# A change to a kernel

A Trainium2 kernel in Tile. Each change is traced through the code before it is run; then its result is given, and at the end why.

## The inputs

From the reference program:

~~~python
D_MODEL = 1024
BATCH = 1
SEQ = 1024
DEPTH = 1
HEAD_DIM = 64
D_MIX = D_MODEL
A_GROUPS = 4
A_WIDTH = A_GROUPS * HEAD_DIM
B_HEADS = 12
B_WIDTH = B_HEADS * HEAD_DIM
CHUNK = 128
DILATED_CONFIGS = ((128, 1), (512, 4), (2048, 16))
NUM_BUCKETS = 32
MAX_DISTANCE = 2048
D_FF = 2816
CONV_WIDTH = 3
IN_COLS = 2 * A_WIDTH + 3 * B_WIDTH
NORM_EPS = 1e-6
NEG_INF = -1e30
kernel_name = "hybrid_gmlp_dilated_attn_convffn"
_first_inputs = setup_inputs
_narrow_inputs = setup_inputs
_drawn_inputs = setup_inputs
def setup_inputs(seed: int = 0) -> dict:
    key = jax.random.key(seed)
    ks = jax.random.split(key, 20)
    f32 = jnp.float32
    def nrm(k, shape, s):
        return jax.random.normal(k, shape, f32) * s
    L = DEPTH
    return {
        "x": jax.random.normal(ks[0], (BATCH, SEQ, D_MODEL), f32),
        "norm_mix_pre": 1.0 + nrm(ks[1], (L, D_MODEL), 0.01),
        "norm_mix_post": 1.0 + nrm(ks[2], (L, D_MODEL), 0.01),
        "norm_ffn_pre": 1.0 + nrm(ks[3], (L, D_MODEL), 0.01),
        "norm_ffn_post": 1.0 + nrm(ks[4], (L, D_MODEL), 0.01),
        "w_in": nrm(ks[5], (L, D_MODEL, IN_COLS), D_MODEL ** -0.5),
        "ln_v_gain": 1.0 + nrm(ks[6], (L, A_GROUPS, HEAD_DIM), 0.01),
        "ln_v_bias": nrm(ks[7], (L, A_GROUPS, HEAD_DIM), 0.01),
        "spatial_w": nrm(ks[8], (L, A_GROUPS, CHUNK, CHUNK), CHUNK ** -0.5),
        "spatial_b": 1.0 + nrm(ks[9], (L, A_GROUPS, CHUNK), 0.01),
        "rel_bias": nrm(ks[10], (NUM_BUCKETS, B_HEADS), 0.5),
        "w_out": nrm(ks[11], (L, D_MIX, D_MODEL), D_MIX ** -0.5),
        "w_gate": nrm(ks[12], (L, D_MODEL, D_FF), D_MODEL ** -0.5),
        "w_up": nrm(ks[13], (L, D_MODEL, D_FF), D_MODEL ** -0.5),
        "conv_w": nrm(ks[14], (L, CONV_WIDTH, D_FF), CONV_WIDTH ** -0.5),
        "conv_b": nrm(ks[15], (L, D_FF), 0.01),
        "w_down": nrm(ks[16], (L, D_FF, D_MODEL), D_FF ** -0.5),
    }
def setup_inputs(seed=0):
    import zlib
    import numpy as np
    out = dict(_first_inputs(seed))
    spreads = {}
    factors = {'norm_mix_pre': 4.969,
     'norm_mix_post': 6.789,
     'norm_ffn_pre': 7.203,
     'norm_ffn_post': 8.0,
     'ln_v_gain': 8.0,
     'ln_v_bias': 8.0,
     'spatial_b': 8.0,
     'conv_b': 8.0}
    for name, (base, spread) in spreads.items():
        noise = np.random.default_rng([zlib.crc32(name.encode()), seed]).standard_normal(out[name].shape)
        drawn = base * np.exp(spread * noise) if base else spread * noise
        out[name] = __import__('jax').numpy.asarray(drawn.astype(out[name].dtype))
    for name, factor in factors.items():
        out[name] = (out[name] * factor).astype(out[name].dtype)
    return out
def setup_inputs(seed=0):
    out = dict(_narrow_inputs(seed))
    wider = {'norm_mix_post': 5.05,
     'norm_ffn_pre': 6.21,
     'norm_ffn_post': 8.51,
     'ln_v_gain': 9.23,
     'ln_v_bias': 9.01,
     'spatial_b': 7.09,
     'conv_b': 7.24}
    for name, times in wider.items():
        mean = out[name].mean()
        out[name] = (mean + times * (out[name] - mean)).astype(out[name].dtype)
    return out
def setup_inputs(seed=0):
    import zlib
    import numpy as np
    out = dict(_drawn_inputs(seed))
    spreads = {}
    factors = {}
    for name, (base, spread) in spreads.items():
        noise = np.random.default_rng([zlib.crc32(name.encode()), seed]).standard_normal(out[name].shape)
        drawn = base * np.exp(spread * noise) if base else spread * noise
        out[name] = __import__('jax').numpy.asarray(drawn.astype(out[name].dtype))
    for name, factor in factors.items():
        out[name] = (out[name] * factor).astype(out[name].dtype)
    return out
~~~

## The kernel

This version passes the check below. Parts that the changes do not touch are left out, as marked.

~~~python
import math
from collections import deque
import numpy as np
import concourse.bass as bass
import concourse.tile as tile
from concourse import mybir
from concourse.masks import make_identity
F = mybir.dt.float32
R = mybir.dt.float32r
AF = mybir.ActivationFunctionType
OP = mybir.AluOpType
AX = mybir.AxisListType
ET = mybir.EngineType
T = 1024
D = 1024
NT = T // 128
KT = D // 128
HEADS = 12
DFF = 2816
NF = DFF // 128
NP = NF // 2
EPS = 1e-6
FILL = ((0, 11), (4, 6, 3), (3, 7, 2, 4), (0, 3, 2, 1, 2))
FILL_AT = {0: ((9, 4), (4, 2, 5), (6, 2, 5, 0), (0, 1, 4, 1, 5)),
# ... lines 25 to 27 left out
FILL_FIRST = 4
WQK_HI = 'aa'
WO_HI = 'dadaddda'
WO_LO = 'pppppppd'
WO_AT = {0: (0, 1), 1: (), 2: (2, 3), 3: (4, 5), 4: (6, 7)}
L = 1152
NCOP = 128
NEG = -1e30
def build(tc, x, g1, g2, g3, g4, w_in, ln_g, ln_b, sp_w, sp_b, rel, w_out, w_gate, w_up,
          conv_w, conv_b, w_down, onehot, lnm, out):
    nc = tc.nc
    pe, act, dve, pool, sp = nc.tensor, nc.scalar, nc.vector, nc.gpsimd, nc.sync
    PSUM = bass.MemoryType.PSUM
    ENG = {"a": act, "d": dve, "p": pool}
    def split(hi, lo, src, hi_eng, lo_eng):
        if hi_eng is act:
            act.activation(hi, src, AF.Copy)
        elif hi_eng is pool:
            pool.tensor_scalar(hi, src, 1.0, None, op0=OP.mult)
        else:
            dve.tensor_copy(hi, src)
        lo_eng.tensor_sub(lo, src, hi.bitcast(F))
    def bcast(ap, n):
        return bass.AP(tensor=ap.tensor, offset=ap.offset, ap=[[0, 128], [1, n]])
    cms = {}
    def open_pool(key, **kw):
        cms[key] = tc.tile_pool(name=key, **kw)
        return cms[key].__enter__()
    def close_pool(key):
        cms.pop(key).__exit__(None, None, None)
    with tc.manual_schedule(engines={ET.PE, ET.SP}), \
            tc.tile_pool(name="const", bufs=1) as cp, \
            tc.tile_pool(name="st", bufs=24) as stp, \
            tc.tile_pool(name="dr", bufs=1, space=bass.MemoryType.DRAM) as dr, \
            tc.tile_pool(name="ps", bufs=1, space=PSUM) as ps:
        mp = open_pool("mp", bufs=32, reuse_waits="tile")
        rp = open_pool("rp", bufs=2, reuse_waits="tile")
        def bank(tag, n, nm):
            return ps.tile([128, 512], F, tag=tag, name=nm, bufs=n)
        def bS(nm):
            return bank("S", 3, nm)
        def bP(nm):
            return bank("P", 2, nm)
        def bO(nm):
            return bank("O", 1, nm)
        def bD(nm):
            return bank("D", 2, nm)
        def htile(nm, dt=R):
            return mp.tile([128, 1024], dt, tag="M", name=nm)
        def mtile(nm, dt=F):
            return mp.tile([128, 1024], dt, tag="M", name=nm)
        def raw(nm):
            return rp.tile([128, 1024], F, tag="raw", name=nm)
        def stat(nm, n=1):
            return stp.tile([128, 4], F, tag="st", name=nm)[:, :n]
        ident = cp.tile([128, 128], F, name="ident")
        make_identity(nc, ident)
        half = cp.tile([128, 1], F, name="half")
        pool.memset(half, -0.5)
        rows = raw("rows")
        cols = cp.tile([128, 100], F, name="cols")
        cw0, cb0, cbs, cg3 = 0, 66, 88, 92
        x1d = dr.tile([T, D], F, name="x1d")
        gd = dr.tile([HEADS, L], F, name="gd")
        gcop = dr.tile([HEADS, NCOP, L], F, name="gcop")
        sD = dr.tile([7, 128, NP, 512], F, name="sD")
        def rstd_of(ss, nm, n=1, width=float(D)):
            m = stat(nm + "m", n)
            pool.tensor_scalar(m, ss, 1.0 / width, EPS, op0=OP.mult, op1=OP.add)
            r = stat(nm + "r", n)
            pool.tensor_tensor(r, m, half.to_broadcast([128, n]), op=OP.pow)
            return r
        HM = {}
        def rstd_half(ss, hf, nm):
            m = stat(nm + "m%d" % hf)
            pool.tensor_scalar(m, ss[:, hf:hf + 1], 1.0 / D, HM.pop(nm) if hf else EPS, op0=OP.mult, op1=OP.add)
            if hf == 0:
                HM[nm] = m
                return None
            r = stat(nm + "r")
            pool.tensor_tensor(r, m, half, op=OP.pow)
            return r
        hT = {}
        def hTv(i, k, w):
            return hT[i // 4, k // 2, w][:, k % 2, (i % 4) * 128:(i % 4 + 1) * 128]
        V = {}
        mixT = [None] * KT
        C0 = {"q": 512, "k": 1280, "v": 2048}
        XT, RAW, WT = {}, {}, {}
# ... lines 117 to 119 left out
        def load_x(i):
            xt = sxp.tile([128, D], F, tag="x", name="x%d" % i)
            w = 512 if i == 0 else D
            for c in range(0, D, w):
                sp.dma_start(xt[:, c:c + w], x[i * 128:(i + 1) * 128, c:c + w])
            XT[i] = xt
        def load_w(key, c0, n, kp):
            r = mtile("r%d" % kp) if key == "uv" else raw("w%s%d" % (key, kp))
            v = r[:, :2 * n].rearrange("p (k c) -> p k c", k=2)
            sp.dma_start(v, w_in[kp * 256:(kp + 1) * 256, c0:c0 + n].rearrange("(k p) c -> p k c", p=128))
            RAW[key, kp] = v
        def split_w(key, n, kp, he, le):
            wp, wd = (sbp, 768) if key == "v0" else (sap, 1024)
            h = wp.tile([128, wd], R, tag="w", name="wh%s%d" % (key, kp))
            l = wp.tile([128, wd], R, tag="w", name="wl%s%d" % (key, kp))
            hv = h[:, :2 * n].rearrange("p (k c) -> p k c", k=2)
            lv = l[:, :2 * n].rearrange("p (k c) -> p k c", k=2)
            split(hv, lv, RAW[key, kp], he, le)
            WT[key, kp] = (hv, lv)
# ... lines 139 to 155 left out
        def trans_x(i):
# ... lines 157 to 162 left out
            for q in range(2):
# ... lines 164 to 167 left out
                for j in range(2):
                    pv = p[:, j * 256:(j + 1) * 256].rearrange("p (k c) -> p k c", k=2)
                    hi, lo = hT[i // 4, 2 * q + j, 0][:, :, s], hT[i // 4, 2 * q + j, 1][:, :, s]
                    split(hi, lo, pv, act, dve)
        def proj_a(key, n, i, nm, mid=None):
            p = bD(nm)
            s = slice(i * 128, (i + 1) * 128)
            for k in range(KT):
                if k == (6 if i == 0 else 4) and mid is not None:
                    mid()
                wh, wl = WT[key, k // 2]
                wh, wl = wh[:, k % 2, :], wl[:, k % 2, :]
                pe.matmul(p[:, :n], hTv(i, k, 0), wh, start=k == 0, stop=False)
                pe.matmul(p[:, :n], hTv(i, k, 0), wl, start=False, stop=False)
                pe.matmul(p[:, :n], hTv(i, k, 1), wh, start=False, stop=k == KT - 1)
            return p
# ... lines 184 to 194 left out
        def load_rows():
            sp.dma_start(rows[0:66, 0:128], conv_w.rearrange("k (f p) -> (k f) p", p=128))
            sp.dma_start(rows[66:88, 0:128], conv_b.rearrange("(f p) -> f p", p=128))
            sp.dma_start(rows[88:92, 0:128], sp_b)
            sp.dma_start(rows[92:100, 0:128], g3.rearrange("(k p) -> k p", p=128))
        def trans_rows():
            pr = bP("rowsT")
            pe.transpose(pr[:, :100], rows[:100, :128], ident[:100, :100])
            dve.tensor_copy(cols[:, :100], pr[:, :100])
# ... lines 204 to 206 left out
        U = [mtile("u0"), mtile("u1")]
        VNh = [mtile("vnh0", R), mtile("vnh1", R)]
        VNl = [mtile("vnl0", R), mtile("vnl1", R)]
        def g4v(a):
            return a.rearrange("p (g d) -> p g d", g=4)
        TM, LR = {}, {}
        def uv_a(i, p):
            c = slice((i % 4) * 256, (i % 4 + 1) * 256)
            TM[i] = tm = mtile("tm%d" % i)
            v, vc, sq = tm[:, 0:256], tm[:, 256:512], tm[:, 512:768]
            act.activation(v, p[:, 256:512], AF.Gelu_apprx_tanh)
            act.activation(U[i // 4][:, c], p[:, 0:256], AF.Gelu_apprx_tanh)
            mu = stat("mu%d" % i, 4)
            dve.tensor_reduce(mu, g4v(v), op=OP.add, axis=AX.X)
            mm = stat("mm%d" % i, 4)
            dve.tensor_scalar(mm, mu, 1.0 / 64, None, op0=OP.mult)
            dve.tensor_sub(g4v(vc), g4v(v), mm[:, :, None].to_broadcast([128, 4, 64]))
            pool.tensor_mul(sq, vc, vc)
        def uv_b(i):
            sq = TM[i][:, 512:768]
            s2 = stat("s2%d" % i, 4)
            dve.tensor_reduce(s2, g4v(sq), op=OP.add, axis=AX.X)
            LR[i] = rstd_of(s2, "ln%d" % i, 4, 64.0)
        def uv_c(i):
            vc = TM[i][:, 256:512]
            dve.tensor_mul(g4v(vc), g4v(vc), LR[i][:, :, None].to_broadcast([128, 4, 64]))
            pool.tensor_mul(vc, vc, lnt[:, 0:256])
            pool.tensor_add(vc, vc, lnt[:, 256:512])
        def uv_d(i):
            c = slice((i % 4) * 256, (i % 4 + 1) * 256)
            split(VNh[i // 4][:, c], VNl[i // 4][:, c], TM[i][:, 256:512], act, dve)
        wT = mtile("wT", R)
        def spatial_prep():
            pool.affine_select(out=sprv, in_=sprv, pattern=[[0, 4], [-1, 128]],
                               compare_op=OP.is_ge, fill=0.0, base=0, channel_multiplier=1)
            p = bP("spT")
            for g in range(4):
                pe.transpose(p[:, g * 128:(g + 1) * 128], sprv[:, g, :], ident)
            act.activation(wT[:, 0:512], p, AF.Copy)
            dve.tensor_sub(wT[:, 512:1024], p, wT.bitcast(F)[:, 0:512])
        for i in range(NT):
            if i == 0:
                load_x(2)
                norm_x(1)
            if i + 2 < NT:
                norm_x(i + 2)
            if i + 3 < NT:
                load_x(i + 3)
            if i == 0:
# ... lines 256 to 262 left out
            def mid():
                if i + 1 < NT:
                    trans_x(i + 1)
                if i >= 1:
                    uv_b(i - 1)
                if i >= 2:
                    uv_d(i - 2)
# ... lines 270 to 278 left out
        BB = []
        def bias_load():
            for c in range(3):
                b = mtile("bb%d" % c)
                sp.dma_start(b[0:32, 0:384], onehot[:, c * 384:(c + 1) * 384])
                sp.dma_start(b[0:12, 384:768], lnm[:, c * 384:(c + 1) * 384])
                sp.dma_start(b[0:32, 768:780], rel)
                BB.append(b)
        def bias_mm(c):
            b = BB[c]
            p = bS("bias%d" % c)
            pe.matmul(p[:12, :384], b[0:32, 768:780], b[0:32, 0:384], start=True, stop=True)
            dve.tensor_add(b[0:12, 384:768], p[:12, :384], b[0:12, 384:768])
        def bias_store():
            for c in range(3):
                sp.dma_start(gd[:, c * 384:(c + 1) * 384], BB[c][0:12, 384:768])
        def bias_copies(h):
            sp.dma_start(gcop[h], bass.AP(tensor=gd.tensor, offset=gd.offset + h * L, ap=[[0, NCOP], [1, L]]))
        def v_out(vg, i, p):
            for j in range(3):
                pr_ = 3 * vg + j
                if i % 4 == 0:
                    V[pr_, i // 4] = mtile("V%d_%d" % (pr_, i // 4), R)
                vt = V[pr_, i // 4].rearrange("p (t x c) -> p t x c", t=4, x=4)[:, i % 4]
                src = p[:, j * 128:(j + 1) * 128].rearrange("p (x c) -> p x c", x=2)
                act.activation(vt[:, 0:4:3, :], src, AF.Copy)
                dve.tensor_sub(vt[:, 1:3, :], src, vt.bitcast(F)[:, 0:4:3, :])
        mixT[0] = mtile("mix0")
        mixT[1] = mtile("mix1")
        def zmix(hf):
            for g in range(4):
                p = bP("z%d_%d" % (hf, g))
                gs = slice(g * 64, (g + 1) * 64)
                vh = VNh[hf].rearrange("p (c d) -> p c d", c=4)[:, :, gs]
                vl = VNl[hf].rearrange("p (c d) -> p c d", c=4)[:, :, gs]
                pz = p[:, 0:256].rearrange("p (c d) -> p c d", c=4)
                wh, wl = wT[:, g * 128:(g + 1) * 128], wT[:, 512 + g * 128:512 + (g + 1) * 128]
                pe.matmul(pz, wh, vh, start=True, stop=False)
                pe.matmul(pz, wh, vl, start=False, stop=False)
                pe.matmul(pz, wl, vh, start=False, stop=True)
                u = U[hf].rearrange("p (c d) -> p c d", c=4)[:, :, gs]
                dve.scalar_tensor_tensor(u, pz, cols[:, cbs + g:cbs + g + 1], u, op0=OP.add, op1=OP.mult)
        def amix(hf):
            for m in range(2):
                p = bP("aT%d_%d" % (hf, m))
                for c in range(4):
                    pe.transpose(p[:, c * 128:(c + 1) * 128], U[hf][:, c * 256 + m * 128:c * 256 + (m + 1) * 128], ident)
                act.activation(mixT[m][:, hf * 512:(hf + 1) * 512], p, AF.Copy)
        bias_load()
        for kp in range(4):
            load_w("v1", C0["v"] + 384, 384, kp)
            split_w("v1", 384, kp, act, dve if kp % 2 else pool)
        for i in range(NT):
            p = proj_a("v0", 384, i, "v0_%d" % i)
            v_out(0, i, p)
            if i == 0:
                uv_b(NT - 1)
                uv_d(NT - 2)
            if i == 1:
                uv_c(NT - 1)
            if i == 2:
                uv_d(NT - 1)
            if i in (1, 4):
                zmix(i // 4)
# ... lines 343 to 349 left out
        WQ, QK, BIAS, ROW = {}, {}, {}, {}
        def load_qk(h):
            r = raw("wqk%d" % h)
            rv = r.rearrange("p (k c) -> p k c", k=KT)
            for j, nm in enumerate("qk"):
                c0 = C0[nm] + h * 64
                sp.dma_start(rv[:, :, j * 64:(j + 1) * 64],
                             w_in[:, c0:c0 + 64].rearrange("(k p) c -> p k c", p=128))
            WQ[h] = []
            for s in range(2):
                wh = ap.tile([128, 512], R, tag="wqh", name="wqh%d_%d" % (h, s), bufs=4)
                wl = ap.tile([128, 512], R, tag="wql", name="wql%d_%d" % (h, s), bufs=4)
                split(wh, wl, r[:, s * 512:(s + 1) * 512], ENG[WQK_HI[s]], pool)
                WQ[h].append((wh, wl))
        def load_bias(h):
            b = ap.tile([128, T], F, tag="bias", name="bias%d" % h, bufs=2)
            for a in range(0, 128, NCOP):
                sp.dma_start(b[a:a + NCOP], bass.AP(tensor=gcop.tensor, offset=gcop.offset + h * NCOP * L + 127 - a,
                                                    ap=[[L - 1, NCOP], [1, T]]))
            BIAS[h] = b
        def proj_qk(h):
            st = {}
            def mm(hf, k, j):
                def f():
                    if k == 0 and j == 0:
                        st[hf] = bD("qk%d_%d" % (h, hf))
                    wh, wl = WQ[h][k // 4]
                    c = slice((k % 4) * 128, (k % 4 + 1) * 128)
                    w = wl[:, c] if j == 2 else wh[:, c]
                    m = hT[hf, k // 2, j == 1][:, k % 2, :]
                    pe.matmul(st[hf], w, m, start=k == 0 and j == 0, stop=k == KT - 1 and j == 2)
                    if k == KT - 1 and j == 2:
                        evac(hf)
                return f
            def evac(hf):
                if hf == 0:
                    QK[h] = tuple(ap2.tile([128, T], R, tag="qk", name="%s%d" % (n, h), bufs=4)
                                  for n in ("Q", "Kh", "Kl"))
                q, kh, kl = QK[h]
                p = st[hf]
                s = slice(hf * 512, (hf + 1) * 512)
                act.activation(kh[64:128, s], p[64:128], AF.Copy)
                act.activation(q[0:64, s], p[0:64], AF.Copy, scale=0.125)
                dve.tensor_sub(kl[64:128, s], p[64:128], kh.bitcast(F)[64:128, s])
                dve.scalar_tensor_tensor(q[64:128, s], p[0:64], 0.125, q.bitcast(F)[0:64, s],
                                         op0=OP.mult, op1=OP.subtract)
                sp.dma_start(kh.bitcast(F)[0:64, s], kh.bitcast(F)[64:128, s])
                sp.dma_start(kl.bitcast(F)[0:64, s], kl.bitcast(F)[64:128, s])
            return [mm(hf, k, j) for hf in range(2) for k in range(KT) for j in range(3)]
        fill = deque()
        def pump(n):
            for _ in range(n):
                if fill:
                    fill.popleft()()
        CH = {4: (256, 384), 5: (384, 384), 6: (384, 512), 7: (512, 512)}
        def qk_row(h, b):
            q, kh, kl = QK[h]
            w = 128 * (b + 1)
            t = ap2.tile([128, T], F, tag="row", name="row%d_%d" % (h, b), bufs=4)
            c0 = 0
            nm = 3.0e38
            for n in CH.get(b, (w,)):
                p = bS("s%d_%d_%d" % (h, b, c0))
                qs = q[:, b * 128:(b + 1) * 128]
                pe.matmul(p[:, :n], qs, kh[:, c0:c0 + n], start=True, stop=False)
                pe.matmul(p[:, :n], qs, kl[:, c0:c0 + n], start=False, stop=True)
                nn = stat("nm%d_%d_%d" % (h, b, c0))
                o = 128 * (7 - b) + c0
                dve.tensor_tensor_reduce(t[:, c0:c0 + n], p[:, :n], BIAS[h][:, o:o + n], -1.0, nm,
                                         op0=OP.add, op1=OP.min, accum_out=nn)
                nm = nn
                c0 += n
            z = stat("z%d_%d" % (h, b))
            act.activation(t[:, :w], t[:, :w], AF.Exp, bias=nm, scale=-1.0, accum_out=z)
# ... lines 424 to 427 left out
        def qk_group(h, g):
            qk_row(h, 2 * g)
            qk_row(h, 2 * g + 1)
        def tpv(h, g, nfill):
            pair, odd = divmod(h, 2)
            if h % 2 == 0 and g == 0:
                mixT[2 + pair] = mtile("mix%d" % (2 + pair))
            r0, r1 = ROW.pop((h, 2 * g)), ROW.pop((h, 2 * g + 1))
            PT = {}
            def trans(u):
                p = bP("pt%d_%d_%d" % (h, g, u))
                j = 2 * u
                n = 4 if u < g else 3
                srcs = [(r0, j), (r1, j)] + ([(r0, j + 1), (r1, j + 1)] if u < g else [(r1, j + 1)])
                for a, (r, jj) in enumerate(srcs):
                    pe.transpose(p[:, a * 128:(a + 1) * 128], r[:, jj * 128:(jj + 1) * 128], ident)
                hi = ap.tile([128, 512], R, tag="pth", name="pth%d_%d_%d" % (h, g, u), bufs=3)
                lo = ap.tile([128, 512], R, tag="ptl", name="ptl%d_%d_%d" % (h, g, u), bufs=2)
# ... lines 446 to 453 left out
            def pv(u):
                for x, t in enumerate(PT[u]):
                    for a in range(2):
                        j = 2 * u + a
                        v = V[pair, j // 4].rearrange("p (t c) -> p t c", t=4)[:, j % 4, odd * 128:(odd + 1) * 128]
                        if u == g and a == 1:
                            ov, s = o[:, 128:256], slice(256, 384)
                        else:
                            ov, s = o[:, 0:256], slice(a * 256, (a + 1) * 256)
                        pe.matmul(ov, v, t[:, s], start=j == 0 and x == 0, stop=x == 1 and j == 2 * g + 1,
                                  skip_group_check=True)
            for u in range(g):
                trans(u + 1)
                pump(nfill[2 + u])
                pv(u)
            def last():
                pv(g)
                tmp = ap.tile([128, 256], F, tag="otmp", name="ot%d_%d" % (h, g), bufs=2)
                a, b = (slice(0, 64), slice(64, 128)) if odd == 0 else (slice(64, 128), slice(0, 64))
                act.activation(tmp[a], o[b, :256], AF.Copy)
                dve.tensor_add(mixT[2 + pair][a, g * 256:(g + 1) * 256], o[a, :256], tmp[a])
# ... lines 475 to 477 left out
        load_bias(0)
        for i in range(NT):
            p = proj_a("v1", 384, i, "v1_%d" % i)
            v_out(1, i, p)
# ... lines 482 to 487 left out
        WO, MS = [], {}
        def load_wo(k):
            r = raw("wo%d" % k)
            sp.dma_start(r, w_out[k * 128:(k + 1) * 128, :])
            wh = htile("woh%d" % k)
            wl = htile("wol%d" % k)
            for s in (slice(0, 512), slice(512, 1024)):
                split(wh[:, s], wl[:, s], r[:, s], ENG[WO_HI[k]], ENG[WO_LO[k]])
            WO.append((wh, wl))
        def mix_split(i, mh, ml, ks):
            s = slice(i * 128, (i + 1) * 128)
            for k in ks:
                src = mixT[k][:, s]
                split(mh[:, k], ml[:, k], src, act if k % 2 else dve, pool if k % 2 else dve)
            MS[i] = (mh, ml)
        YP = {}
        def wout_mm(i, ks, get):
            def mm(hf, k, j):
                def f():
                    if k == 0 and j == 0:
                        YP[i, hf] = get("y%d_%d" % (i, hf))
                    m = MS[i][1 if j == 2 else 0][:, k]
                    w = WO[k][1 if j == 1 else 0][:, hf * 512:(hf + 1) * 512]
                    pe.matmul(YP[i, hf], m, w, start=k == 0 and j == 0, stop=k == KT - 1 and j == 2)
                return f
            return [mm(hf, k, j) for k in ks for hf in range(2) for j in range(3)]
# ... lines 514 to 516 left out
        fill.extend(proj_qk(1))
        last_pv = lambda: None
        for h in range(HEADS):
            if h + 1 < HEADS:
# ... lines 521 to 525 left out
            if h == HEADS - 1:
                pump(len(fill))
                fill.extend(wout_mm(0, range(KT - 1), bD))
            for g in range(4):
                if g < 3:
# ... lines 531 to 533 left out
                if h == HEADS - 2:
                    if g == 0:
                        m0 = [mtile("ms0_%d" % s, R).rearrange("p (k c) -> p k c", k=KT) for s in range(2)]
                        mix_split(0, m0[0], m0[1], range(KT - 1))
                    for k in WO_AT[g]:
                        load_wo(k)
# ... lines 540 to 545 left out
                if g == 3 and h == HEADS - 2:
                    pump(len(fill))
                    for k in WO_AT[4]:
                        load_wo(k)
        pump(len(fill))
        last_pv()
        close_pool("ag")
# ... lines 553 to 555 left out
        def btile(nm, dt=F):
            return bp.tile([128, 1024], dt, tag="b", name=nm)
        g2t = btile("g2t")
        XB, YB = {}, {}
        STG = {}
        HS = {}
        TO = (0, 1, 2, 3, 4, 6, 5, 7)
        def mix_tiles(i):
            return [btile("ms%d_%d" % (i, s), R).rearrange("p (k c) -> p k c", k=KT) for s in range(2)]
        def load_xb(i):
            xt = btile("xb%d" % i)
            sp.dma_start(xt, x[i * 128:(i + 1) * 128, :])
            XB[i] = xt
        def wout_end(i):
            y = btile("yb%d" % i)
            YB[i] = y
            pp = [YP[i, 0], YP[i, 1]]
            ss = stat("ssb%d" % i, 2)
            for hf in range(2):
                act.activation(y[:, hf * 512:(hf + 1) * 512], pp[hf], AF.Square, accum_out=ss[:, hf:hf + 1])
                r = rstd_half(ss, hf, "n2_%d" % i)
            for hf in range(2):
                s = slice(hf * 512, (hf + 1) * 512)
                dve.scalar_tensor_tensor(y[:, s], pp[hf], r, g2t[:, s], op0=OP.mult, op1=OP.mult)
            dve.tensor_add(y, y, XB[i])
            hn = XB[i]
            ss3 = stat("ssc%d" % i)
            act.activation(hn, y, AF.Square, accum_out=ss3)
            r3 = rstd_of(ss3, "n3_%d" % i)
            dve.tensor_scalar(hn, y, r3, None, op0=OP.mult)
        def store_x1(i):
            sp.dma_start(x1d[i * 128:(i + 1) * 128, :], YB[i])
        def h2_half(i, q, get):
            if i < 2:
                STG[i, q] = [mtile("stg%d_%d_%d" % (i, q, kp)).rearrange("p (k c) -> p k c", k=2)
                             for kp in range(2)]
            hn = XB[i]
# ... lines 593 to 596 left out
            for kp in range(2):
                for k in range(2):
                    kk = 4 * q + 2 * kp + k
                    act.activation(STG[i % 2, q][kp][:, k, s],
                                   p[:, (2 * kp + k) * 128:(2 * kp + k + 1) * 128],
                                   AF.Copy, scale=cols[:, cg3 + kk:cg3 + kk + 1])
        def h2_trans(i, get):
            for q in range(2):
                h2_half(i, q, get)
        def kv(t):
            return t.rearrange("p (k c) -> p k c", k=2)
        SRC = {}
        def blk(e, q, kp, m0, m1):
            return STG[e, q][kp][:, :, m0 * 128:m1 * 128]
        def hsplit(n, m0, m1):
            for kp in range(2):
                for w in range(2):
                    if (n, w, kp) not in HS:
                        nm = "hs%d_%d_%d" % (n, w, kp)
                        HS[n, w, kp] = kv(rp.tile([128, 1024], R, tag="raw", name=nm) if (n, w) == (3, 1)
                                          else mtile(nm, R))
                h, l = [HS[n, w, kp][:, :, m0 * 128:m1 * 128] for w in range(2)]
                src = SRC[kp] if n == 5 else STG[{1: (0, 0), 2: (0, 1), 4: (1, 1), 6: (0, 0), 7: (1, 0), 3: (0, 1)}[n]][kp]
                split(h, l, src[:, :, m0 * 128:m1 * 128], act, dve)
        def hs_sums(m0, m1):
            s = slice(m0 * 128, m1 * 128)
            for kp in range(2):
                if kp not in SRC:
                    SRC[kp] = kv(raw("hsum%d" % kp))
                a11, a12, a21, a22 = [blk(e, q, kp, m0, m1) for e in range(2) for q in range(2)]
                s1 = SRC[kp][:, :, s]
                dve.tensor_add(s1, a21, a22)
                dve.tensor_sub(a21, a11, a21)
                dve.tensor_sub(a11, s1, a11)
                dve.tensor_sub(a12, a12, a11)
        RW, TW, WT7 = {}, {}, {}
        def load_gu(u):
            nm, p = u
            r = wg.tile([128, KT, 2, 128], F, tag="raw", name="w%s%d" % u)
            sp.dma_start(r, (w_gate if nm == "g" else w_up)[:, p * 256:(p + 1) * 256]
                         .rearrange("(k q) (j c) -> q k j c", q=128, j=2))
            RW[u] = r
        HALF = {}
        def load_half(u):
            HALF[u] = btile("wh%s%d" % u).rearrange("p (k c) -> p k c", k=KT)
            sp.dma_start(HALF[u], (w_gate if u[0] == "g" else w_up)[:, u[1] * 256:u[1] * 256 + 128]
                         .rearrange("(k q) c -> q k c", q=128))
        def wblk(u, l, j):
            if u not in RW:
                return HALF[u][:, 4 * l:4 * l + 4, :]
            return RW[u][:, 4 * l:4 * l + 4, j, :]
        def tw(u, a):
            key = (u, a // 2)
            if key not in TW:
                TW[key] = (btile if u in U[:2] else mtile)("t%s%d_%d" % (u + (a // 2,))).rearrange("p (a k c) -> p a k c", a=2, k=4)
            return TW[key][:, a % 2]
        def tsums(u):
            pool.tensor_sub(tw(u, 0), wblk(u, 0, 1), wblk(u, 0, 0))
            dve.tensor_sub(tw(u, 1), wblk(u, 1, 1), tw(u, 0))
            dve.tensor_sub(tw(u, 2), wblk(u, 1, 1), wblk(u, 0, 1))
            pool.tensor_sub(tw(u, 3), wblk(u, 1, 0), tw(u, 1))
        def wsplit(u, n):
            if (u, 0) not in TW and n in (6, 7, 5, 4):
                tsums(u)
            src = {1: lambda: wblk(u, 0, 0), 2: lambda: wblk(u, 1, 0), 3: lambda: wblk(u, 1, 1),
                   4: lambda: tw(u, 3), 5: lambda: tw(u, 0), 6: lambda: tw(u, 1), 7: lambda: tw(u, 2)}[n]()
            t = mtile("wt%s%d_%d" % (u + (n,)), R)
            hv, lv = [t[:, w * 512:(w + 1) * 512].rearrange("p (k c) -> p k c", k=4) for w in range(2)]
            split(hv, lv, src, act, dve)
            WT7[u, n] = t
        ORDER = (1, 6, 2, 7, 5, 4, 3)
        def col(kk, f):
            return cols[:, cw0 + kk * NF + f:cw0 + kk * NF + f + 1]
        G, C, BK, TMP = {}, {}, {}, {}
        def par(t, e):
            return t.rearrange("p (j e c) -> p j e c", j=4, e=2)[:, :, e, :]
        def v3(a):
            return a.rearrange("p (j c) -> p j c", c=128)
        def temp(u, a):
            if (u, a // 2) not in TMP:
                TMP[u, a // 2] = btile("tmp%s%d_%d" % (u + (a // 2,)))
            return TMP[u, a // 2][:, (a % 2) * 512:(a % 2 + 1) * 512]
        BANKS = {"g": {"A": bS, "B": bS, "C": bS, "E": bO}, "u": {"A": bP, "B": bP, "C": bD, "E": bD}}
        KEY = {1: "A", 2: "A", 6: "B", 7: "B", 5: "C", 3: "C", 4: "E"}
        FIRST, LAST = (1, 6, 5, 4), (2, 7, 3, 4)
        def prod(u, n):
            nm, p = u
            key = KEY[n]
            first, last = n in FIRST, n in LAST
            if first:
                BK[u, key] = BANKS[nm][key]("%s%s%d" % (key, nm, p))
            b = BK[u, key]
            t = WT7.pop((u, n))
            for k in range(4):
                wh, wl = t[:, k * 128:(k + 1) * 128], t[:, 512 + k * 128:512 + (k + 1) * 128]
                hh, hl = [HS[n, w, k // 2][:, k % 2, :] for w in range(2)]
                pe.matmul(b, wh, hh, start=first and k == 0, stop=False, skip_group_check=True)
                pe.matmul(b, wh, hl, start=False, stop=False, skip_group_check=True)
                pe.matmul(b, wl, hh, start=False, stop=last and k == 3, skip_group_check=True)
            DONE.setdefault(u, set()).add(n)
            evac(u, n)
            if n == 7 and 4 in DONE[u]:
                evac(u, 4)
        DONE, CONV, LATE = {}, set(), []
        def gtile(f):
            if f not in G:
                G[f] = btile("G%d" % f)
            return G[f]
        def evac(u, n):
            nm, p = u
            b = BK[u, KEY[n]]
            if n == 1:
                act.activation(temp(u, 0), b, AF.Copy)
                return
            if n in (6, 7):
                dve.tensor_add(temp(u, n - 5), b, temp(u, 0))
                return
            if n == 4 and 7 not in DONE[u]:
                return
            if n == 2 and nm == "u" and p not in CONV:
                LATE.append((u, n))
                return
            j, e = {2: (0, 0), 5: (1, 1), 4: (0, 1), 3: (1, 0)}[n]
            t = {2: None, 5: 2, 4: 2, 3: 1}[n]
            f = 2 * p + j
            if nm == "g":
                o = par(gtile(f), e)
                if t is None:
                    act.activation(o, v3(b), AF.Copy)
                else:
                    dve.tensor_add(o, v3(b), v3(temp(u, t)))
            else:
                o = par(C[f], e)
                if t is None:
                    dve.tensor_mul(o, v3(b), o)
                else:
                    d = {5: 3, 4: 0, 3: 1}[n]
                    dve.tensor_add(temp(u, d), b, temp(u, t))
                    dve.tensor_mul(o, v3(temp(u, d)), o)
        def conv(p):
            for f in (2 * p, 2 * p + 1):
                C[f] = btile("c%d" % f)
                c, g = C[f], G[f]
                act.activation(c, g, AF.Identity, scale=col(2, f), bias=cols[:, cb0 + f:cb0 + f + 1])
                for d in (1, 2):
                    dve.scalar_tensor_tensor(c[:, d:T], g[:, 0:T - d], col(2 - d, f), c[:, d:T],
                                             op0=OP.mult, op1=OP.add)
                act.activation(c, c, AF.Gelu_apprx_tanh)
            CONV.add(p)
            while LATE:
                evac(*LATE.pop())
        def store_c(p):
            c0, c1 = C.pop(2 * p), C.pop(2 * p + 1)
            a11, a21, a12, a22 = [par(c, e) for c in (c0, c1) for e in range(2)]
            def put(n, src):
                (act if p == NP - 1 else sp).dma_start(sD[n - 1, :, p, :].rearrange("p (j c) -> p j c", c=128), src)
            put(1, a11)
            put(2, a12)
            put(4, a22)
            ta, tb = btile("Sa%d" % p), btile("Sb%d" % p)
            s1, s2, s3, s4 = [v3(t[:, a * 512:(a + 1) * 512]) for t in (ta, tb) for a in range(2)]
            pool.tensor_add(s1, a21, a22)
            pool.tensor_sub(s2, s1, a11)
            pool.tensor_sub(s3, a11, a21)
            pool.tensor_sub(s4, a12, s2)
            for n, t in ((5, s1), (6, s2), (7, s3), (3, s4)):
                put(n, t)
        SF, WR, TS, ST, TT_, XL, SS, X, YG = {}, {}, {}, {}, {}, {}, {}, {}, {}
        DORD = (1, 2, 6, 7, 5, 3, 4)
        NL = 5
        STEPS = [(n, p) for n in DORD for p in range(NP)]
        def load_d(n, p, early):
            nm = "sf%d_%d" % (n, p)
            t = mtile(nm)[:, 0:512] if early else qp.tile([128, 512], F, tag="sf", name=nm, bufs=5)
            sp.dma_start(t, sD[n - 1, :, p, :])
            SF[n, p] = t
            if n in (1, 2):
                f = 2 * p + n - 1
                WR[f] = mtile("wd%d" % f)
                sp.dma_start(WR[f], w_down[f * 128:(f + 1) * 128, :])
        def dblk(p, j, h):
            return WR[2 * p + j][:, h * 512:(h + 1) * 512]
        def split_s(n, p):
            ST[n, p] = t = mtile("s%d_%d" % (n, p), R)
            split(t[:, 0:512], t[:, 512:1024], SF.pop((n, p)), act, dve)
        def split_t(n, p):
            t = mtile("t%d_%d" % (n, p), R)
            hi, lo = t[:, 0:512], t[:, 512:1024]
            if n in (5, 7):
                src = qp.tile([128, 512], F, tag="tm", name="tm%d_%d" % (n, p), bufs=2)
# ... lines 787 to 790 left out
            elif n == 5:
                dve.tensor_sub(src, dblk(p, 0, 1), dblk(p, 0, 0))
            else:
                src = TS[p]
            split(hi, lo, src, act, dve)
            TT_[n, p] = t
        def tsum_d(n, p):
            if n == 1:
                TS[p] = qp.tile([128, 512], F, tag="ts", name="ts%d" % p, bufs=NP)
                dve.tensor_sub(TS[p], dblk(p, 0, 1), dblk(p, 0, 0))
            elif n == 2:
                dve.tensor_sub(TS[p], dblk(p, 1, 1), TS[p])
            elif n == 3:
                dve.tensor_sub(TS[p], dblk(p, 1, 0), TS[p])
        SETA, SETB = (bS, bS, bS, bO), (bP, bP, bD, bD)
        DSET = {1: SETA, 2: SETA, 6: SETB, 7: SETB, 5: SETA, 3: SETA, 4: SETB}
        BD = {}
        def mm_d(n, p, m, first, last):
            if first and n in FIRST:
                BD[n, m] = DSET[n][m]("d%d_%d" % (n, m))
            b = BD[n, m]
            st, tt = ST[n, p], TT_[n, p]
            s = slice(m * 128, (m + 1) * 128)
            sh, sl, th, tl = st[:, :512][:, s], st[:, 512:][:, s], tt[:, :512], tt[:, 512:]
            for q, (l, r) in enumerate(((sh, th), (sh, tl), (sl, th))):
                pe.matmul(b, l, r, start=first and n in FIRST and q == 0, stop=last and n in LAST and q == 2,
                          skip_group_check=True)
        def xt(k, m):
            if (k, m) not in X:
                X[k, m] = qp.tile([128, 512], F, tag="x", name="x%s_%d" % (k, m), bufs=16)
            return X[k, m]
        def square(i, hf, y):
            if i not in SS:
                SS[i] = stat("ssd%d" % i, 2)
            jk = mtile("jk%d_%d" % (i, hf))[:, :512]
            act.activation(jk, y, AF.Square, accum_out=SS[i][:, hf:hf + 1])
        def gain(hf, y):
            pool.tensor_mul(y, y, YG["g4"][:, hf * 512:(hf + 1) * 512])
        def rstd_d(i):
            m = stat("n4m%d" % i, 1)
            pool.tensor_tensor(m, SS[i][:, 0:1], SS[i][:, 1:2], op=OP.add)
            return rstd_of(m, "n4_%d" % i)
        def load_x1(i):
            t = mtile("x1_%d" % i)
            sp.dma_start(t, x1d[i * 128:(i + 1) * 128, :])
            XL[i] = t
        def final(i, ys):
            r = rstd_d(i)
            for hf, y in enumerate(ys):
                s = slice(hf * 512, (hf + 1) * 512)
                dve.scalar_tensor_tensor(y, y, r, XL[i][:, s], op0=OP.mult, op1=OP.add)
                sp.dma_start(out[i * 128:(i + 1) * 128, s], y)
# ... lines 843 to 847 left out
            elif n == 2:
                act.activation(xt("12", m), b, AF.Copy)
            elif n == 6:
                BD[7, m] = b
                dve.tensor_add(xt("6", m), b, xt("1", m))
            elif n == 7:
                dve.tensor_add(xt("1", m), b, xt("1", m))
            elif n == 5:
                BD[3, m] = b
                dve.tensor_add(xt("5", m), b, xt("1", m))
            elif n == 3:
                dve.tensor_add(xt("6", m), b, xt("6", m))
            elif n == 4:
                y = xt("1", m)
                dve.tensor_add(y, b, y)
        LL, LS = 5, 3
        def ahead_l(x, early=False):
            if x < len(STEPS):
                load_d(*STEPS[x], early)
        def ahead_s(x):
            if x < len(STEPS):
                split_s(*STEPS[x])
                split_t(*STEPS[x])
                n, p = STEPS[x]
                if n in (2, 3) or (n == 1 and p >= LS + 2):
                    tsum_d(n, p)
        U = [(nm, p) for p in range(NP) for nm in "gu"]
        SEQ = [(u, n) for u in U[:3] for n in (1, 2)] + [(u, 4) for u in U[:2]]
        SEQ += [(u, n) for u in U[:2] for n in (6, 7, 5, 3)] + [(U[2], n) for n in (6, 7, 5, 4, 3)]
        SEQ += [(u, n) for u in U[3:] for n in ORDER]
        LOOK = 3
        mix_split(0, m0[0], m0[1], [KT - 1])
        load_xb(0)
        sp.dma_start(g2t, bcast(g2, D))
        load_xb(1)
        for f in wout_mm(0, [KT - 1], bD):
            f()
        wout_end(0)
        mt = mix_tiles(1)
        mix_split(1, mt[0], mt[1], range(KT))
        for c in range(1, NT):
            i = TO[c]
            if c + 1 < NT:
                mt = mix_tiles(TO[c + 1])
                mix_split(TO[c + 1], mt[0], mt[1], range(KT))
            if c == 5:
                load_gu(U[0])
                load_gu(U[1])
            if c == 6:
                load_half(U[2])
                hsplit(1, 0, 2)
                hsplit(2, 0, 2)
                hs_sums(0, 2)
            for x_, f in enumerate(wout_mm(i, range(KT), bS if c % 2 else bD)):
                if x_ == 42:
                    h2_trans(TO[c - 1], bP)
                    store_x1(TO[c - 1])
                    if c + 1 < NT:
                        load_xb(TO[c + 1])
                    if c == 6:
                        hsplit(1, 2, 4)
                        hsplit(2, 2, 4)
                f()
            wout_end(i)
        for j in range(2):
            wsplit(*SEQ[j])
        hs_sums(2, 3)
        for j in range(2, LOOK):
            wsplit(*SEQ[j])
        loaded = 2
        LS_ = len(SEQ)
        PRE = {LS_ - 5: lambda: [ahead_l(x, True) for x in range(2)], LS_ - 3: lambda: [ahead_l(x, True) for x in range(2, LL)],
               LS_ - 2: lambda: [ahead_s(x) for x in range(LS)]}
        for j, (u, n) in enumerate(SEQ):
            if j == 0:
                tsums(U[0])
            if j == 1:
                tsums(U[1])
            if j == 4:
                h2_trans(NT - 1, bD)
                store_x1(NT - 1)
                for a in (4, 6, 7):
                    hsplit(a, 0, 3)
                hsplit(4, 3, 4)
                hs_sums(3, 4)
                hsplit(6, 3, 4)
                hsplit(7, 3, 4)
                hsplit(5, 0, 4)
                hsplit(3, 0, 4)
            if j + LOOK < len(SEQ):
                wsplit(*SEQ[j + LOOK])
                if SEQ[j + LOOK][1] == 3 and loaded < len(U):
                    load_gu(U[loaded])
                    loaded += 1
            if j in PRE:
                PRE[j]()
            prod(u, n)
            if n == 3 and u[0] == "g":
                conv(u[1])
            if n == 7 and u[0] == "g" and u[1] > 0:
                store_c(u[1] - 1)
        store_c(NP - 1)
        for key in ("bg", "wg", "rp"):
            close_pool(key)
        qp = open_pool("qp", bufs=1, reuse_waits="tile")
        late = [p for p in range(LS + 2)]
        for x_, (n, p) in enumerate(STEPS):
            ahead_l(x_ + LL)
            ahead_s(x_ + LS)
            if x_ >= 4 and late and n == 1:
                tsum_d(1, late.pop(0))
            if n == 4 and p >= NP - NL:
                continue
            for m in range(4):
                mm_d(n, p, m, p == 0, p == NP - 1)
                if p == NP - 1:
                    evac_d(n, m)
            if n == 3 and p == 0:
                YG["g4"] = mtile("g4t")
                sp.dma_start(YG["g4"], bcast(g4, D))
            if n == 3 and p in (2, 4, 6, 8):
                m = (p - 2) // 2
                square(2 * m, 0, xt("12", m))
                gain(0, xt("12", m))
                square(2 * m + 1, 1, xt("5", m))
                gain(1, xt("5", m))
            if n == 4 and p < 4:
# ... lines 975 to 982 left out
        for m in range(4):
# ... lines 984 to 989 left out
            final(i, (xt("1", m), xt("5", m)))
            if i + 4 < NT:
                load_x1(i + 4)
        close_pool("qp")
# ... lines 994 to 1009 left out
_INS = ["x", "norm_mix_pre", "norm_mix_post", "norm_ffn_pre", "norm_ffn_post", "w_in", "ln_v_gain",
        "ln_v_bias", "spatial_w", "spatial_b", "rel_bias", "w_out", "w_gate", "w_up", "conv_w",
        "conv_b", "w_down"]
_SHAPES = {"x": (T, D), "norm_mix_pre": (D,), "norm_mix_post": (D,), "norm_ffn_pre": (D,),
           "norm_ffn_post": (D,), "w_in": (D, 2816), "ln_v_gain": (256,), "ln_v_bias": (256,),
           "spatial_w": (4, 128, 128), "spatial_b": (4, 128), "rel_bias": (32, 12), "w_out": (D, D),
           "w_gate": (D, DFF), "w_up": (D, DFF), "conv_w": (3, DFF), "conv_b": (DFF,), "w_down": (DFF, D)}
def kernel(**inputs):
    import concourse.bacc as bacc
# ... lines 1019 to 1024 left out
    for name, a in arrays.items():
        args.append(nc.dram_tensor(name, a.shape, mybir.dt.from_np(a.dtype), kind="ExternalInput").ap())
    o = nc.dram_tensor("out_0", (T, D), F, kind="ExternalOutput").ap()
    with tile.TileContext(nc, schedule_with_timeline_sim=True) as tc:
        build(tc, *args, o)
    r = run_bass_kernel_spmd(nc, [arrays], core_ids=[0])
    return r.results[0]["out_0"].reshape(1, T, D)
~~~

## The check

Each version is built for the chip and then run in the instruction-level simulator with its race detector on. The run must end, and the outputs must be finite and agree with the reference within bounds. A version can fail by a data race, a semaphore race, a deadlock, NaN or inf, wrong values, a read of memory that it has not written, or a refusal by the build. The simulator fills memory that was never written with NaN and refuses most reads of bytes that still belong to an earlier tile. Tile gives a tile its slot at its first write; tiles of one tag take their slots in the order in which the code first writes them, while other ready work may be reordered; a deadlock over slots is found when the kernel is built.

## Change 1, to the kernel above

~~~diff
--- before.py
+++ after.py
@@ -637,18 +637,19 @@
                          .rearrange("(k q) (j c) -> q k j c", q=128, j=2))
             RW[u] = r
         HALF = {}
-        def load_half(u):
-            HALF[u] = btile("wh%s%d" % u).rearrange("p (k c) -> p k c", k=KT)
-            sp.dma_start(HALF[u], (w_gate if u[0] == "g" else w_up)[:, u[1] * 256:u[1] * 256 + 128]
+        def load_half(u, j):
+            HALF[u, j] = btile("wh%s%d_%d" % (u + (j,))).rearrange("p (k c) -> p k c", k=KT)
+            c0 = u[1] * 256 + j * 128
+            sp.dma_start(HALF[u, j], (w_gate if u[0] == "g" else w_up)[:, c0:c0 + 128]
                          .rearrange("(k q) c -> q k c", q=128))
         def wblk(u, l, j):
-            if u not in RW:
-                return HALF[u][:, 4 * l:4 * l + 4, :]
+            if (u, j) in HALF:
+                return HALF[u, j][:, 4 * l:4 * l + 4, :]
             return RW[u][:, 4 * l:4 * l + 4, j, :]
         def tw(u, a):
             key = (u, a // 2)
             if key not in TW:
-                TW[key] = (btile if u in U[:2] else mtile)("t%s%d_%d" % (u + (a // 2,))).rearrange("p (a k c) -> p a k c", a=2, k=4)
+                TW[key] = (btile if u == U[0] else mtile)("t%s%d_%d" % (u + (a // 2,))).rearrange("p (a k c) -> p a k c", a=2, k=4)
             return TW[key][:, a % 2]
         def tsums(u):
             pool.tensor_sub(tw(u, 0), wblk(u, 0, 1), wblk(u, 0, 0))
@@ -713,7 +714,7 @@
                 return
             if n == 4 and 7 not in DONE[u]:
                 return
-            if n == 2 and nm == "u" and p not in CONV:
+            if nm == "u" and p not in CONV:
                 LATE.append((u, n))
                 return
             j, e = {2: (0, 0), 5: (1, 1), 4: (0, 1), 3: (1, 0)}[n]
@@ -744,7 +745,7 @@
                 act.activation(c, c, AF.Gelu_apprx_tanh)
             CONV.add(p)
             while LATE:
-                evac(*LATE.pop())
+                evac(*LATE.pop(0))
         def store_c(p):
             c0, c1 = C.pop(2 * p), C.pop(2 * p + 1)
             a11, a21, a12, a22 = [par(c, e) for c in (c0, c1) for e in range(2)]
@@ -872,8 +873,8 @@
                 if n in (2, 3) or (n == 1 and p >= LS + 2):
                     tsum_d(n, p)
         U = [(nm, p) for p in range(NP) for nm in "gu"]
-        SEQ = [(u, n) for u in U[:3] for n in (1, 2)] + [(u, 4) for u in U[:2]]
-        SEQ += [(u, n) for u in U[:2] for n in (6, 7, 5, 3)] + [(U[2], n) for n in (6, 7, 5, 4, 3)]
+        HEAD = "1a 1b 2a 1c 2b 2c 4a 6a 6b 7a 5a 7b 3a 4b 6c 5b 7c 5c 3b 4c 3c".split()
+        SEQ = [(U["abc".index(x[1])], int(x[0])) for x in HEAD]
         SEQ += [(u, n) for u in U[3:] for n in ORDER]
         LOOK = 3
         mix_split(0, m0[0], m0[1], [KT - 1])
@@ -894,49 +895,57 @@
                 load_gu(U[0])
                 load_gu(U[1])
             if c == 6:
-                load_half(U[2])
+                load_half(U[2], 0)
                 hsplit(1, 0, 2)
                 hsplit(2, 0, 2)
                 hs_sums(0, 2)
-            for x_, f in enumerate(wout_mm(i, range(KT), bS if c % 2 else bD)):
-                if x_ == 42:
-                    h2_trans(TO[c - 1], bP)
-                    store_x1(TO[c - 1])
-                    if c + 1 < NT:
-                        load_xb(TO[c + 1])
-                    if c == 6:
-                        hsplit(1, 2, 4)
-                        hsplit(2, 2, 4)
+            for f in wout_mm(i, range(KT), bS if c % 2 else bD):
                 f()
-            wout_end(i)
-        for j in range(2):
+            if c < 6:
+                wout_end(i)
+            else:
+                with tc.high_priority(400):
+                    wout_end(i)
+            if c + 1 < NT:
+                h2_trans(TO[c - 1], bP)
+                store_x1(TO[c - 1])
+                load_xb(TO[c + 1])
+            if c == 6:
+                hsplit(1, 2, 4)
+                hsplit(2, 2, 4)
+        for j in range(LOOK):
             wsplit(*SEQ[j])
-        hs_sums(2, 3)
-        for j in range(2, LOOK):
-            wsplit(*SEQ[j])
-        loaded = 2
+        loaded = 3
         LS_ = len(SEQ)
-        PRE = {LS_ - 5: lambda: [ahead_l(x, True) for x in range(2)], LS_ - 3: lambda: [ahead_l(x, True) for x in range(2, LL)],
+        PRE = {LS_ - 5: lambda: [ahead_l(x, True) for x in range(2)],
+               LS_ - 3: lambda: [ahead_l(x, True) for x in range(2, LL)],
                LS_ - 2: lambda: [ahead_s(x) for x in range(LS)]}
         for j, (u, n) in enumerate(SEQ):
-            if j == 0:
+            if j == 1:
+                with tc.high_priority(400):
+                    h2_trans(TO[NT - 2], bD)
+                store_x1(TO[NT - 2])
                 tsums(U[0])
-            if j == 1:
-                tsums(U[1])
+                hs_sums(2, 3)
+                hsplit(4, 0, 3)
+            if j == 2:
+                load_half(U[2], 1)
+                hsplit(6, 0, 3)
+                hsplit(7, 0, 3)
             if j == 4:
-                h2_trans(NT - 1, bD)
+                with tc.high_priority(400):
+                    h2_trans(NT - 1, bD)
                 store_x1(NT - 1)
-                for a in (4, 6, 7):
-                    hsplit(a, 0, 3)
                 hsplit(4, 3, 4)
                 hs_sums(3, 4)
                 hsplit(6, 3, 4)
                 hsplit(7, 3, 4)
+                tsums(U[1])
                 hsplit(5, 0, 4)
                 hsplit(3, 0, 4)
             if j + LOOK < len(SEQ):
                 wsplit(*SEQ[j + LOOK])
-                if SEQ[j + LOOK][1] == 3 and loaded < len(U):
+                if SEQ[j + LOOK][1] == 3 and SEQ[j + LOOK][0] != U[2] and loaded < len(U):
                     load_gu(U[loaded])
                     loaded += 1
             if j in PRE:
@@ -944,7 +953,7 @@
             prod(u, n)
             if n == 3 and u[0] == "g":
                 conv(u[1])
-            if n == 7 and u[0] == "g" and u[1] > 0:
+            if n == 4 and u[0] == "g" and u[1] > 0:
                 store_c(u[1] - 1)
         store_c(NP - 1)
         for key in ("bg", "wg", "rp"):
~~~

### Trace

1. The hunks in diff order.
- `load_half(u, j)` and `wblk`: `HALF` is keyed `(u, j)`, one tag `b` tile each. `tw` gives only `U[0]` tag `b` tiles, so `U[1]` moves to tag `M`.
- `evac`: any u evacuation before `CONV` holds `p` goes to `LATE`, which is now drained from the front.
- `SEQ`: a new 21-entry `HEAD`.
- wout loop: `h2_trans`, `store_x1` and `load_xb` follow `wout_end`. The last two `wout_end` calls sit under `tc.high_priority(400)`. The trip c=7 no longer transposes.
- Product loop: `h2_trans(5)` at j=1 on D banks, hsplit and hs_sums moved, `load_half(U[2], 1)` at j=2, `tsums(U[1])` at j=4, `loaded = 3`, `store_c` at n=4.

2. Is each of the 21 products present once? a is 1,2,4,6,7,5,3. b is 1,2,6,7,4,5,3. c is 1,2,6,7,5,4,3. That is seven each, so `len(SEQ)` stays 154 and the `PRE` indices keep their meaning. Positions: 1a0 1b1 2a2 1c3 2b4 2c5 4a6 6a7 6b8 7a9 5a10 7b11 3a12 4b13 6c14 5b15 7c16 5c17 3b18 4c19 3c20.

3. Do the evacuations read temps already written? n=6 and 7 read temp 0 from n=1. n=5 and n=4 read temp 2 from n=7: 5a(10) follows 7a(9), 4b(13) and 5b(15) follow 7b(11), and 5c(17) and 4c(19) follow 7c(16). 4a(6) comes before 7a, so it returns at `7 not in DONE[u]`, and `prod` calls `evac(u, 4)` after 7a. n=3 reads temp 1 from n=6. All hold.

4. What reaches `LATE`? `conv(0)` runs after 3a(12). Before it, only 2b(4) reaches the changed test, since 1, 6 and 7 return earlier. 4b, 5b and 3b come after it. For later pairs g finishes before u starts. `CONV.add(p)` precedes the drain, so 2b then finds `C[0]`. Its bank has had 1b's evacuation and 2b's products, with nothing after.

5. PSUM tiles. S (3): y7 takes two, then 1a, 1c, 6a, 5a, 6c, 5c. 5a needs one of the earlier banks, and 1a's bank is finished with 2a's evacuation. 6c needs 1c's bank, done after 2c(5). 5c needs 6a's, done after 7a. P (2): 1b, held until `conv(0)`, and 6b. The next P is u1's at index 21, because both late h2_trans calls use D. D (2): y5, then h2_trans(5), h2_trans(7), 4b, 5b. O (1): 4a is read at 7a and 4c comes at 19. PE is in written order, and no request waits on a later PE instruction. A `start` clears the `has_written` bits of its whole 2 KiB bank, as the Trainium skill's PSUM page states, but each product group has its own bank tile.

6. Are all eight x tiles transposed once? `TO` = 0,1,2,3,4,6,5,7. c=1 does 0, c=2 does 1, and so on to c=6, which does 6. `TO[6]`=5 comes at j=1 and 7 at j=4. `load_xb(TO[c+1])` at the end of c precedes `wout_end(TO[c+1])`, and 0 and 1 are loaded up front. `x1d` gets all eight stores.

7. Are STG columns read before they are written? Block m of parity e is tile 2m+e (the slice in h2_half is left out; the passing code's calls agree with this). At c=6, hs_sums(0,2) needs tiles 0 to 3, done by c=4. `hsplit(1, 2, 4)` and `hsplit(2, 2, 4)` need 4 and 6. 4 is from c=5, and 6 is transposed a few lines above. hs_sums(2,3) at j=1 needs 4 and 5, and h2_trans(5) is just above. `hsplit(4, 0, 3)` reads 1, 3 and 5. hs_sums(3,4) at j=4 needs 6 and 7.

8. Do the in-place sums overwrite something still needed? hs_sums changes a21, a11 and a12. hsplit 1 and 2 read a11 and a12 originals and complete at c=6 before sums over columns 2 and 3. hsplit 6 and 7 over 0..2 at j=2 follow sums 0..2. 5 and 3 follow all sums. `HS[4]` is needed first by 4a at j=6 and is complete at j=4.

9. Weights. wsplit(1c) at j=0 and wsplit(2c) at j=2 read `HALF[U2, 0]` from c=6. tsums(U2) fires inside wsplit(6c) at j=11, after half 1 at j=2. 3c's wsplit is at j=17. `RW[U[2]]` is never read, since both halves are in `HALF`. tsums(U0) at j=1 precedes wsplit(4a) at j=3, and tsums(U1) at j=4 precedes wsplit(6b) at j=5, so neither runs twice. Loads: wsplit(3a) at j=9 brings U3, wsplit(3b) at j=15 brings U4, 3c is skipped, and U3's n=3 brings U5. U3 is first read at j=18 and U4 at j=25. Each load takes the slot of a unit whose last split was just written, and at most two are live.

10. Tag M has 32 slots, and HS ends with 26 of them (28 less two in `raw`). Does the moved `tw` overfill it?
- c=6: WO 16 + STG 8 + HS 8 = 32, with mixT freed by the last mix_split.
- j=2: STG 8 + HS 20 + WT 2,3,4 = 31, and WT5 makes 32.
- j=3: WT6 waits for WT2, released by prod(2), which needs nothing later.
- j=4: before tsums, 28 + WT 3..6. prod(3) frees WT3. hsplit 4, hs_sums, hsplit 6 and 7, all written earlier and needing no new M slot, free six STG tiles. Then tw 2 + HS5 4 + STG 2 + HS 20 + WT 3 = 31. HS3 kp0 makes 32, its split frees one STG tile, and kp1 takes that.
- Afterwards 26 + tw 2 + WT 4 = 32.

11. Both U1 and U2 sums at j=11? U1's key 1 dies at wsplit(4b), j=10. Key 0 lives to wsplit(5b), j=12. So 26 + 1 + WT 11,12,13 + U2's 2 = 32. WT14 waits for prod(11), and WT15 for prod(12). Both products have their WT tiles already, so the waits drain with no cycle. U3's sums come at j=19, after U2's last use at j=16.

12. Tag `b`; its pool line is left out. In the old order, before h2_trans(7) on PE, XB7, YB7, HALF, four tw, Ta0, G0 and Tb0 likely coexist, because prod(2b) waits for the evacuation into Tb0. So at least 10 slots likely exist. New at the same point: XB7, YB7, two halves, two tw, Ta0, Tb0, G0, Tc0 = 10. At c=6: g2t, four ms, HALF, XB6, YB6, XB5 = 9, and YB5 makes 10, with two ms dead by then. At conv(0), H1, Tb0, Tb1, Tc0, G0..G2, c0, c1 = 9. At store_c(0), H1, Tc0, Tc1, G2, G3, c0, c1, Sa, Sb = 9. None exceeds 10. On SP, `load_half(U[2], 1)` follows store_x1(5), so it does not block the release of YB5.

13. Is `store_c(0)` early? It is now at 4c(19), after 3b(18), the last multiply into C[0] and C[1]. At 7c(16) it would have been too early, and that line was moved. Later pairs reach n=4 with the former u finished, and conv(p) at n=3 comes after it.

14. `tc.high_priority(400)` has its definition out of sight, and the Trainium skill does not say what it accepts. It changes priority only. Data edges and the first-write order of tags stand, and PE stays in manual order.

15. Weighing: no printed line gives a wrong read, a lost evacuation or a slot cycle. The riskiest new access is U1's sums in tag M, which reach exactly 32 slots. It is closed by the position of `tsums(U[1])` after `hsplit(7, 3, 4)`, and by the releases through prod(11) and prod(12). The residual risk is a slot deadlock in tag `b` or M found at the build. The forecast is a pass.

Verdict before the run: it passes the check (chance of passing: 85 in 100).

### Result

The version passed the check. It also gave the right result on a Trainium2 chip.

## Why change 1 passed

A near version read memory that it had not written, or went out of bounds:

~~~text
RuntimeError: Attempt to read data for sbuf tensor tmpg1_1_6761 (id: 1206) accessed memory that's potentially conflicting with
  - tmpg0_1_6618 (line 557, 
~~~

From that version to this one:

~~~diff
--- before.py
+++ after.py
@@ -874,5 +874,5 @@
                     tsum_d(n, p)
         U = [(nm, p) for p in range(NP) for nm in "gu"]
-        HEAD = "1a 1b 2a 1c 2b 2c 4a 6a 6b 7a 5a 7b 3a 4b 6c 5b 5c 7c 3b 4c 3c".split()
+        HEAD = "1a 1b 2a 1c 2b 2c 4a 6a 6b 7a 5a 7b 3a 4b 6c 5b 7c 5c 3b 4c 3c".split()
         SEQ = [(U["abc".index(x[1])], int(x[0])) for x in HEAD]
         SEQ += [(u, n) for u in U[3:] for n in ORDER]
~~~

The easiest break is the hand-written order in `HEAD`. For `n == 5`, `evac` executes `dve.tensor_add(o, v3(b), v3(temp(u, t)))` with `t` = 2. The only writer of temp 2 is the n=7 evacuation, `dve.tensor_add(temp(u, n - 5), b, temp(u, 0))`. `temp` creates its tile on first use, whether that use reads or writes, and neither `prod` nor `evac` guards n=5. Only n=4 has a guard, `if n == 4 and 7 not in DONE[u]`.

The passing list has `7c 5c`, at positions 16 and 17. The near version has `5c 7c`, and `c` is `U[2]`, that is `("g", 1)`. Its 5c evacuation therefore creates `tmpg1_1` and reads it before 7c fills it. The message names this read of `tmpg1_1_6761` as conflicting with `tmpg0_1_6618`, the temp pair of `U[0]`, whose bytes presumably still occupied that slot. Units a and b already had 7 before 5 in both lists.

The deciding rule comes from the code (7 before 5) and from the check, which refuses a read of bytes of an earlier tile. The rest of the change also holds in the passing run: `store_c` moved to n=4, after 3b, and `LATE` is drained once `CONV` has the pair.

The trace in hindsight. Step 3 decided it: "5c(17) and 4c(19) follow 7c(16)" is exactly the order that the near version breaks. Recounting found three slips, none of which changes the verdict. Step 1 says that any early u evacuation goes to `LATE`, but n=1, 6 and 7 return before that test, as step 4 says. Step 12 counts H1 at `store_c(0)`, though its last read is the wsplit of 3c at j=17, two trips earlier. Its old-order count also holds HALF and YB7 until `h2_trans(7)`, though the last read of HALF is the wsplit of 2c at j=2 and `store_x1(7)` on SP needs nothing from that transpose, so the reason given does not establish 10. The positions in `HEAD`, the 154 products, the wsplit trips at 3 ahead, the bank turns and the tag M sums of 31 and 32 all agree with the code.

Step 12 infers "at least 10 slots" from the old order, since the pool line is left out. Step 7 assumes the slice left out of `h2_half`, and step 14 rests on an unseen `tc.high_priority`. The pass settles that the slots sufficed and that the build accepted the priority blocks. The reported chip run also gave the right result. The pass does not reveal the actual slot count of tag `b`.

To carry over. When a change reorders a hand-written product sequence whose evacuations share temporaries created on first use, list the writer of each temporary for every unit and check that its position precedes each reader. A guard on one reader, here n=4, does not cover another, here n=5.
